# A change to a kernel

A Trainium2 kernel in raw Bass. Each change is traced through the code before it is run; then its result is given, and at the end why.

## The inputs

From the reference program:

~~~python
D_MODEL = 1024
BATCH = 1
SEQ = 2048
DEPTH = 1
MEM_LEN = 256
SB_HEADS = 4
SB_HEAD_DIM = 128
SB_WIDTH = SB_HEADS * SB_HEAD_DIM
Q_BLOCK = 128
POOL_WINDOWS = (2, 4, 8, 16)
POOL_GROUPS = 4
POOL_GROUP_DIM = 128
POOL_WIDTH = POOL_GROUPS * POOL_GROUP_DIM
LRU_BLOCKS = 8
LRU_BLOCK_DIM = 64
LRU_WIDTH = LRU_BLOCKS * LRU_BLOCK_DIM
CONV_WIDTH = 4
LRU_C = 8.0
XA_HEADS = 4
XA_HEAD_DIM = 128
XA_WIDTH = XA_HEADS * XA_HEAD_DIM
N_BRANCH = 4
BRANCH_WIDTH = 512
DN_ALPHA = (2 * DEPTH) ** 0.25
DN_BETA = (8 * DEPTH) ** -0.25
LN_EPS = 1e-5
SPLIT_SIZES = (SB_WIDTH, SB_WIDTH, SB_WIDTH, SB_WIDTH, POOL_WIDTH, POOL_WIDTH, LRU_WIDTH, LRU_WIDTH, XA_WIDTH, XA_WIDTH, N_BRANCH * D_MODEL)
IN_WIDTH = 10 * 512 + N_BRANCH * D_MODEL
kernel_name = 'hybrid_stickbreak_pool_rglru_memxattn'
_drawn_inputs = setup_inputs
def setup_inputs(seed: int = 0) -> dict:
    key = jax.random.key(seed)
    ks = jax.random.split(key, 20)
    f32 = jnp.float32
    nrm = lambda k, shape, fan_in, mult=1.0: jax.random.normal(k, shape, f32) * (fan_in ** -0.5) * mult
    x = jax.random.normal(ks[0], (BATCH, SEQ, D_MODEL), f32)
    mem = jax.random.normal(ks[1], (BATCH, MEM_LEN, D_MODEL), f32)
    w_in = nrm(ks[2], (DEPTH, D_MODEL, IN_WIDTH), D_MODEL)
    w_pool = nrm(ks[3], (DEPTH, POOL_GROUPS, POOL_GROUP_DIM, POOL_GROUP_DIM), POOL_GROUP_DIM)
    pool_scale = 1.0 + 0.02 * jax.random.normal(ks[4], (DEPTH, POOL_WIDTH), f32)
    conv_w = nrm(ks[5], (DEPTH, CONV_WIDTH, LRU_WIDTH), CONV_WIDTH)
    conv_b = 0.01 * jax.random.normal(ks[6], (DEPTH, LRU_WIDTH), f32)
    w_rg = nrm(ks[7], (DEPTH, LRU_BLOCKS, LRU_BLOCK_DIM, LRU_BLOCK_DIM), LRU_BLOCK_DIM)
    b_rg = 0.01 * jax.random.normal(ks[8], (DEPTH, LRU_WIDTH), f32)
    w_ig = nrm(ks[9], (DEPTH, LRU_BLOCKS, LRU_BLOCK_DIM, LRU_BLOCK_DIM), LRU_BLOCK_DIM)
    b_ig = 0.01 * jax.random.normal(ks[10], (DEPTH, LRU_WIDTH), f32)
    a_c = jax.random.uniform(ks[11], (DEPTH, LRU_WIDTH), f32, minval=0.9, maxval=0.999)
    sig = a_c ** (1.0 / LRU_C)
    lru_L = jnp.log(sig) - jnp.log1p(-sig)
    w_mem_kv = nrm(ks[12], (DEPTH, D_MODEL, 2 * XA_WIDTH), D_MODEL)
    w_branch = nrm(ks[13], (DEPTH, N_BRANCH, BRANCH_WIDTH, D_MODEL), BRANCH_WIDTH, DN_BETA)
    w_out = nrm(ks[14], (DEPTH, D_MODEL, D_MODEL), D_MODEL, DN_BETA)
    ln_g = 1.0 + 0.02 * jax.random.normal(ks[15], (DEPTH, D_MODEL), f32)
    ln_b = 0.02 * jax.random.normal(ks[16], (DEPTH, D_MODEL), f32)
    return {'x': x, 'mem': mem, 'w_in': w_in, 'w_pool': w_pool, 'pool_scale': pool_scale,
            'conv_w': conv_w, 'conv_b': conv_b, 'w_rg': w_rg, 'b_rg': b_rg, 'w_ig': w_ig, 'b_ig': b_ig,
            'lru_L': lru_L, 'w_mem_kv': w_mem_kv, 'w_branch': w_branch, 'w_out': w_out,
            'ln_g': ln_g, 'ln_b': ln_b}
def setup_inputs(seed=0):
    import zlib
    import numpy as np
    out = dict(_drawn_inputs(seed))
    spreads = {}
    factors = {'mem': 6.048,
     'pool_scale': 200.0,
     'conv_b': 200.0,
     'b_rg': 200.0,
     'b_ig': 200.0,
     'w_mem_kv': 5.701,
     'ln_g': 23.431,
     'ln_b': 23.421,
     'conv_w': 25.984,
     'w_rg': 64.0,
     'w_ig': 37.592,
     'lru_L': 44.536}
    for name, (base, spread) in spreads.items():
        noise = np.random.default_rng([zlib.crc32(name.encode()), seed]).standard_normal(out[name].shape)
        drawn = base * np.exp(spread * noise) if base else spread * noise
        out[name] = __import__('jax').numpy.asarray(drawn.astype(out[name].dtype))
    for name, factor in factors.items():
        out[name] = (out[name] * factor).astype(out[name].dtype)
    return out
~~~

## The kernel

This version passes the check below. Parts that the changes do not touch are left out, as marked.

~~~python
from contextlib import ExitStack
import concourse.bass as bass
from concourse import mybir
F32 = mybir.dt.float32
F32R = mybir.dt.float32r
ALU = mybir.AluOpType
ACT = mybir.ActivationFunctionType
AX_X = mybir.AxisListType.X
P = 128
SEQ = 2048
D = 1024
MEM = 256
HALVES = 2
T = SEQ // HALVES
C = 512
# ... lines 16 to 47 left out
PLAIN = {B11: (0, 0), B11 + 1: (2, 0), B21: (4, 0), B21 + 1: (6, 0), B22: (4, 1), B22 + 1: (6, 1)}
PLACE = (0, 1, 2, 3, 8, 9, 4, 5, 6, 7, 10, 11, 12, 13)
SUM_ORDER = ((T1, T1 + 1, T3, T3 + 1, T2, T2 + 1, T4, T4 + 1), (T3, T3 + 1, T1, T1 + 1, T2, T2 + 1, T4, T4 + 1))
# ... lines 51 to 57 stand in the diff
LEAD = 4
def wait_if(engine, semaphore, count):
    if count > 0:
        engine.wait_ge(semaphore, count)
def steps_of(half):
    out = []
    for c in range(NC):
        own = half * NC + c
        for k in range(own, -1, -1):
            for j in range(BLOCKS):
                out.append((c, k, j, C - P * (j + 1) if k == own else 0, k == own, k == 0))
    return out
STEPS = [steps_of(h) for h in range(HALVES)]
NS = [len(s) for s in STEPS]
ENDS = [[max(i for i, step in enumerate(s) if step[0] == c) for c in range(NC)] for s in STEPS]
ND = NC * BLOCKS
def first_step(half, h):
    return half * HEADS * NS[0] + h * NS[half]
def first_group(half, h):
    return first_step(half, h) // BLOCKS
def diagonals(half, h, s):
    return (half * HEADS + h) * ND + sum(step[4] for step in STEPS[half][:s + 1])
def filling(half, h):
    g0 = half * PAIRS
# ... lines 82 to 90 stand in the diff
    part = sum(share_of(half, t) for t in range(min(s + 1, NS[half] + TAIL)))
    made = 2 * LEAD + (n - 2 * LEAD) * part // whole
# ... lines 93 to 95 left out
def stage_of(g):
    l = g % PAIRS
    for name, first, n in (("head", 0, 0), ("merge", M0, 0), ("pool", POOL0, 1), ("merge", M1, 1), ("lru", LRU0, 2),
                           ("merge", M2, 2), ("xa", XA0, 3), ("merge", M3, 3)):
        if l >= first:
            found = name, n, l - first
    return found
def build(nc, xt, xrow, memt, w8, w4, wgate, wpool, prm, cst, ln_g, ln_b, out):
    with ExitStack() as ctx:
        base = (nc.sbuf_base + 31) // 32 * 32
        KIB = 1024
        def at(name, kib, shape, dt=F32):
            return nc.alloc_sbuf_tensor_at(name, [P] + shape, dt, offset=base + int(kib * KIB))
        def sem(name):
            return ctx.enter_context(nc.semaphore(name))
        XBH = [at(f"XBH{b}", 8 * PLACE[b], [2, C], F32R) for b in range(NU)]
        XBL = [at(f"XBL{b}", 8 * PLACE[b] + 4, [2, C], F32R) for b in range(NU)]
# ... lines 113 to 117 left out
        R = 148
        RC = R + 71.25
        Y = [at(f"Y{h}", R + k, [T]) for h, k in enumerate((20, 24, 12, 16))]
        YL = [at(f"YL{h}", R + k, [T], F32R) for h, k in enumerate((20, 24, 12, 16))]
        B = R + 48.03125
# ... lines 123 to 132 stand in the diff
        LHALO = at("LHALO", RC + 2.46875, [KB, 4])
        PHALO = at("PHALO", RC + 2.53125, [KB, HALO])
        SM = at("SM", RC + 2.78125, [32])
        SM2 = at("SM2", RC + 2.90625, [64])
        STATS = at("STATS", RC + 3.15625, [TB, 12])
        ST = [at(f"ST{i}", R + 4 * i, [T]) for i in range(3)]
        STL = [at(f"STL{i}", R + 4 * i, [T], F32R) for i in range(3)]
        KHT = [at(f"KHT{i}", R + 12 + 4 * i, [T], F32R) for i in range(2)]
# ... lines 141 to 153 stand in the diff
        PS = [at(f"PS{i}", R + 32 + 4.0625 * i, [HALO + T]) for i in range(2)]
        PLH = at("PLH", R + 40.125, [T], F32R)
        PLL = at("PLL", R + 44.125, [T], F32R)
# ... lines 157 to 159 left out
        WPH = at("WPH", R + 2, [HEADS, P], F32R)
        WPL = at("WPL", R + 28, [HEADS, P], F32R)
# ... lines 162 to 164 left out
        XC = [at(f"XC{i}", R + 32 + 4 * i, [T]) for i in range(2)]
# ... lines 166 to 168 left out
        WGR = at("WGR", R + 68.25, [2, P])
        XQH = at("XQH", R + 32, [T], F32R)
        PR = [at(f"PR{c}", R + 36 + 4 * c, [C // P, MEM]) for c in range(NC)]
        PTH = [at(f"PTH{c}", R + k, [MEM // P, C], F32R) for c, k in enumerate((44, 60.25))]
        PTL = [at(f"PTL{c}", R + k, [MEM // P, C], F32R) for c, k in enumerate((0, 64.25))]
        XQL = at("XQL", R + 48, [T], F32R)
        XQR = at("XQR", R + 48, [T])
        AG = [at(f"AG{i}", R + 52 + 4 * i, [T]) for i in range(2)]
        KM = [at(f"KM{i}", R + 68.25 + i, [MEM], F32R) for i in range(2)]
        VM = [at(f"VM{i}", R + k, [MEM // P, P], F32R) for i, k in enumerate((70.25, 28))]
        WO = [[at(f"WO{i}H", 32 * i, [KD, C], F32R), at(f"WO{i}L", 32 * i + 16, [KD, C], F32R)] for i in range(2)]
        MERGED = at("MERGED", 64, [FT, T])
        MH = [at(f"MH{i}", 96 + 4 * i, [KD, P], F32R) for i in range(2)]
        ML = [at(f"ML{i}", 104 + 4 * i, [KD, P], F32R) for i in range(2)]
# ... lines 183 to 189 left out
        MW = at("MW", 32, [MEM_TILES, KD, P])
        MRAW = at("MRAW", R + 8, [KD, MEM])
# ... lines 192 to 195 left out
        pk_v = nc.dram_tensor("pk_v", (HEADS, P, SEQ // P, 2, P), F32).ap()
# ... lines 197 to 203 left out
        Z0, Z1, JX, ACC, OB = bank("Z0"), bank("Z1"), bank("JX"), bank("ACC"), bank("OB")
        ZB, TB_ = [Z0, Z1], [JX, ACC]
        BR = [[Z0, Z1], [ACC, OB]]
        KBANK = [ACC, OB, JX, J[2]]
        ROWS = J + [JX, Z0, Z1, ACC, OB]
        w_raw, w_hi, s_raw = [sem(f"w_raw{i}") for i in range(2)], sem("w_hi"), sem("s_raw")
        a_lo, s_lo, t_lo = sem("a_lo"), sem("s_lo"), sem("t_lo")
        pr_done, cp_done, ad_done = sem("pr_done"), sem("cp_done"), sem("ad_done")
        x_in, t_raw, x_hi, x_lo = [sem(f"x_in{i}") for i in range(KD // 2)], sem("t_raw"), sem("x_hi"), sem("x_lo")
        big_raw = [sem(f"big_raw{k}") for k in range(FT)]
        c_in, c_made, exp_l, small = sem("c_in"), sem("c_made"), sem("exp_l"), sem("small")
        m_in = [sem(f"m_in{i}") for i in range(2)]
        mk_hi, mk_kept = sem("mk_hi"), sem("mk_kept")
# ... lines 217 to 227 stand in the diff
        branch_done, gate_sig, mu_done, merged = sem("branch_done"), sem("gate_sig"), sem("mu_done"), sem("merged")
        m_kept, mb_in, m_back = [sem(f"m_kept{i}") for i in range(2)], [sem(f"mb_in{i}") for i in range(2)], sem("m_back")
        pw_in, pw_hi, pw_lo = sem("pw_in"), sem("pw_hi"), sem("pw_lo")
        pl_f, pl_hi, pl_lo, mix_done = sem("pl_f"), sem("pl_hi"), sem("pl_lo"), sem("mix_done")
        gw_in, xc_act, xc_f = sem("gw_in"), sem("xc_act"), sem("xc_f")
        gates_done, l_sig, l_act = sem("gates_done"), sem("l_sig"), sem("l_act")
        l_var, l_root = sem("l_var"), sem("l_root")
        km_back, vm_back, xq_hi, xq_lo = sem("km_back"), sem("vm_back"), sem("xq_hi"), sem("xq_lo")
        sc_done, pt_hi, mx_done, ex_done = sem("sc_done"), sem("pt_hi"), sem("mx_done"), sem("ex_done")
        nm_done, tr_done, pt_done, xo_done = sem("nm_done"), sem("tr_done"), sem("pt_done"), sem("xo_done")
        wo_hi = sem("wo_hi")
        wo_dve, wo_pool = sem("wo_dve"), sem("wo_pool")
        mt_hi, mt_lod, mt_lop = sem("mt_hi"), sem("mt_lod"), sem("mt_lop")
        row_done, row_free, stat_done = sem("row_done"), sem("row_free"), sem("stat_done")
        xr_in, ln_in, var_done, std_done = [sem(f"xr_in{i}") for i in range(3)], sem("ln_in"), sem("var_done"), sem("std_done")
        inv_done, scaled, o_ready, o_rest = sem("inv_done"), sem("scaled"), sem("o_ready"), sem("o_rest")
        o_out = [sem(f"o_out{i}") for i in range(3)]
# ... lines 245 to 247 left out
        S_END = [first_step(half, HEADS) for half in range(HALVES)]
        G_END = [first_group(half, HEADS) for half in range(HALVES)]
        def y_count(half, n, h=KB):
            return half * NB * KB * NC + (n * KB + h) * NC
        def f_count(half, n, f=FT):
            return (half * NB + n) * FT + f
        def add_count(half, n, f=FT):
# ... lines 255 to 285 left out
        def _(sp):
# ... lines 287 to 312 left out
            def keep_values(g):
                half, h = g // PAIRS, g % PAIRS // 2
                hh = half * HEADS + h
                for part, of in enumerate((STL[(hh + 2) % 3], STL[(hh + 1) % 3])):
                    sp.wait_ge(v_blk, 2 * hh + 2)
                    sp.dma_start(pk_v[h, :, half * TB:(half + 1) * TB, part, :],
                                 of[:].bitcast(F32).rearrange("p (b m) -> p b m", m=P)).then_inc(v_kept, 16)
            def load_k(half, h, i):
                n, k = first_group(half, h) + i, STEPS[half][BLOCKS * i][1]
                if i == 0:
# ... lines 323 to 335 stand in the diff
                if i == 1 and l + 1 < PAIRS and g != PAIRS:
                    load_w(g + 1, 1)
# ... lines 338 to 350 left out
            def attention(half, h):
                ns, fill = NS[half], filling(half, h)
                for g, i in fill[:filled(half, h, -1)]:
                    piece(g, i)
                for s in range(ns + TAIL + 1):
                    if BLOCKS <= s and s % BLOCKS == 0 and s + BLOCKS < ns:
                        load_k(half, h, s // BLOCKS + 1)
                    if s in (ns, ns + 1) and h + 1 < HEADS:
                        load_k(half, h + 1, s - ns)
# ... lines 360 to 369 stand in the diff
            def load_merged(half, n, f):
                if f < 2:
# ... lines 372 to 550 left out
        def _(pe):
            def pass3(to, w, x, first):
                (wh, wl), (xh, xl) = w, x
                nc.tensor.matmul(to, wh, xh, start=first, stop=True, skip_group_check=True)
                nc.tensor.matmul(to, wh, xl, start=False, stop=True, skip_group_check=True)
                return nc.tensor.matmul(to, wl, xh, start=False, stop=True, skip_group_check=True)
            def block_product(to, w, w0, b, first, ks):
                for k in ks:
                    mm = pass3(to[:], (w[0][:, w0 + k, :], w[1][:, w0 + k, :]), (XBH[b][:, k, :], XBL[b][:, k, :]),
                               first and k == 0)
                return mm
            ONE, SUMMED, TWO = (WH1, WL1), (WHS, WLS), (WH2, WL2)
            def piece(g, i, ks=(0, 1)):
# ... lines 564 to 596 left out
                mm = block_product(to, w, w0 + i % 2 * 2, i, i in (0, 2, 4, 12), ks)
                if ks[-1] == 0:
                    return
                if i % 2:
                    mm.then_inc(pr_done, 1)
                if l < 2 * HEADS and l % 2 and i in (10, 12):
                    turn(g, 0 if i == 10 else 1)
            def turn(g, part):
# ... lines 605 to 610 left out
                for j in range(4):
                    mm = nc.tensor.transpose(c[:, j * P:(j + 1) * P], v[:, (4 * part + j) * P:(4 * part + j + 1) * P],
                                             IDENT[:])
                mm.then_inc(v_tr, 1)
# ... lines 615 to 619 left out
            for h in range(HEADS):
                pe.wait_ge(big_raw[h], 16)
                for k in range(KD):
                    if h == 0 and k % (KD // 2) == 0:
                        pe.wait_ge(m_in[2 * k // KD], 16)
                    mm = nc.tensor.matmul(KBANK[h][:, 0:MEM], MW[:, h, k, :], MRAW[:, k, :], start=k == 0,
                                          stop=k == KD - 1)
                mm.then_inc(mk_done, 1)
            def memory_all_values():
                for k in range(HEADS, MEM_TILES):
                    pe.wait_ge(big_raw[k], 16)
                for m in range(MEM // P):
                    to = BR[0][m][:].rearrange("p (h d) -> p h d", h=HEADS)
                    for k in range(KD):
                        mm = nc.tensor.matmul(to, MRAW[:, k, m * P:(m + 1) * P], MW[:, HEADS:, k, :], start=k == 0,
                                              stop=k == KD - 1)
                    mm.then_inc(mv_done, 1)
                pe.wait_ge(c_made, CONSTANTS)
            def scores(half, h, s):
                gs = first_step(half, h) + s
                c, k, j, a, diag, end = STEPS[half][s]
                n = gs // BLOCKS
# ... lines 642 to 645 left out
                    wait_if(pe, row_free, 2 * TB * half)
                if j == 0:
# ... lines 648 to 679 stand in the diff
                    piece(g, i)
                for s in range(ns + TAIL + 1):
# ... lines 682 to 688 stand in the diff
                        turned(half, h, s - TURN)
            def branch(half, n, i):
                for p in range(2):
# ... lines 692 to 694 left out
                    for k in range(KB):
                        if f == 0:
                            pe.wait_ge(y_lo, (half * NB + n) * KB + k + 1)
                        for m, (w, y) in enumerate(((BH, YH), (BH, YL), (BL, YH))):
                            for c in range(NC):
                                mm = nc.tensor.matmul(BR[p][c][:], w[p][:, k, :], y[k][:, c * C:(c + 1) * C],
                                                      start=(k == 0 and m == 0), stop=(k == KB - 1 and m == 2))
                    mm.then_inc(branch_done, 1)
# ... lines 703 to 710 left out
            def mixing(half, h):
# ... lines 712 to 715 left out
                for c in range(NC):
                    s = slice(c * C, (c + 1) * C)
                    mm = pass3([Z0, Z1][c][:], (WPH[:, h, :], WPL[:, h, :]), (PLH[:, s], PLL[:, s]), True)
                mm.then_inc(mix_done, 1)
            def gates(half, h):
# ... lines 721 to 726 left out
                for r in range(2):
                    for c in range(NC):
                        s = slice(c * C, (c + 1) * C)
                        mm = nc.tensor.matmul(BR[r][c][:], WGR[:, r, :], XC[h % 2][:, s], start=True, stop=True)
                    mm.then_inc(gates_done, 1)
            def memory_scores(half, h):
# ... lines 733 to 738 left out
                for c in range(NC):
                    if c:
                        wait_if(pe, y_f, y_count(half, 3, h))
                    for t in range(C // P):
                        q = slice(c * C + t * P, c * C + (t + 1) * P)
                        to = BR[c][t // 2][:, (t % 2) * MEM:(t % 2 + 1) * MEM]
                        mm = pass3(to, (XQH[:, q], XQL[:, q]), (KM[0][:], KM[1][:]), True)
                        if t % 2:
                            mm.then_inc(sc_done, 1)
            def memory_turned(half, h):
                hh = half * HEADS + h
                for c in range(NC):
                    pe.wait_ge(nm_done, 4 * (NC * hh + c + 1))
                    for m in range(MEM // P):
                        for t in range(C // P):
                            mm = nc.tensor.transpose(BR[c][m][:, t * P:(t + 1) * P], PR[c][:, t, m * P:(m + 1) * P],
                                                     IDENT[:])
                        mm.then_inc(tr_done, 1)
            def memory_values(half, h):
# ... lines 758 to 760 left out
                for c in range(NC):
                    for m in range(MEM // P):
                        mm = pass3(BR[1][c][:], (VM[0][:, m, :], VM[1][:, m, :]), (PTH[c][:, m, :], PTL[c][:, m, :]), m == 0)
                    mm.then_inc(xo_done, 1)
            for half in range(HALVES):
# ... lines 766 to 782 left out
                def part_of(t, part, ks):
                    to = ROWS[(2 * t + part) % 8]
                    for k in ks:
                        mm = pass3(to[:], (MH[t % 2][:, k, :], ML[t % 2][:, k, :]), (WO[part][0][:, k, :],
# ... lines 787 to 818 left out
        def _(act):
# ... lines 820 to 823 left out
            def first_tile(g):
# ... lines 825 to 828 left out
                nc.scalar.copy(WH1[:], RAW[0][:]).then_inc(w_hi, 1)
            def sums_of(g, second):
                act.wait_ge(s_raw, 4 * g + (4 if second else 2))
                wait_if(act, pr_done, PRODUCTS * (g - 1) + (6 if second else 4))
                k = slice(8, 16) if second else slice(0, 8)
                nc.scalar.copy(WHS[:, k, :], SR[:, k, :]).then_inc(w_hi, 1)
            def second_tile(g):
                act.wait_ge(w_raw[1], 16 * (g + 1))
                wait_if(act, pr_done, PRODUCTS * g)
                nc.scalar.copy(WH2[:], RAW[1][:, 4:8, :]).then_inc(w_hi, 1)
# ... lines 839 to 843 left out
            def room(g, p):
# ... lines 845 to 858 left out
                elif kind == "merge" and n == 0:
                    if i == 0:
                        act.wait_ge(q_kept, 16 * HEADS * (half + 1))
                        act.wait_ge(k_kept, 32 * HEADS * (half + 1))
# ... lines 863 to 869 stand in the diff
                        act.wait_ge(xo_done, NC * HEADS * (half + 1))
                    if n == 1 and i:
# ... lines 872 to 895 left out
            def shared(g, p, c, bank, made):
                act.wait_ge(pr_done, PRODUCTS * g + made)
                nc.scalar.copy(dest(g)[p][:, c * C:(c + 1) * C], J[(g + bank) % 2][:]).then_inc(cp_done, 1)
# ... lines 899 to 940 left out
            def silu_of(half, n, h, g, raw):
                wait_if(act, branch_done, f_count(half, n - 1) if n else half * NB * FT)
                act.wait_ge(ad_done, 4 * g + 4)
                nc.scalar.activation(Y[h if n else 2 + h % 2][:], raw, ACT.Tanh, scale=0.5).then_inc(sig, 1)
            def unit_hi(half, u):
# ... lines 946 to 965 left out
                nc.scalar.copy(hi, raw).then_inc(x_hi, 1)
            def keys_of(h):
                act.wait_ge(mk_done, h + 1)
                nc.scalar.copy(KMA[0][:, h, :], KBANK[h][:, 0:MEM]).then_inc(mk_hi, 1)
# ... lines 970 to 980 left out
            for dst, col, n in ((IDENT, C_ID, P), (NEVER, C_NEVER, P)):
                nc.scalar.copy(dst[:], CRAW[:, col:col + n]).then_inc(c_made, 1)
            nc.scalar.copy(COUNT[:].rearrange("p a b -> p (a b)"), CRAW[:, C_CNT:C_ALL]).then_inc(c_made, 1)
            unit_hi(0, 4)
            unit_hi(0, 5)
            def shares(half, h, s):
                gs = first_step(half, h) + s
                c, k, j, a, diag, end = STEPS[half][s]
# ... lines 989 to 1011 stand in the diff
                wait_if(act, z_done, first_step(half, h))
                if h == 0:
# ... lines 1014 to 1017 left out
            def split_queries(half, h):
# ... lines 1019 to 1021 left out
                nc.scalar.mul(QH[:], QR[:], SCALE).then_inc(q_hi, 1)
            def attention(half, h):
                ns, fill = NS[half], filling(half, h)
                split_queries(half, h)
                if h == 0:
                    table(SET_SIGMOID)
                act.wait_ge(k_kept, 32 * (half * HEADS + h + 1))
                silu_of(half, 0, h, half * PAIRS + 2 * h + 1, ST[(half * HEADS + h) % 3][:])
# ... lines 1030 to 1039 stand in the diff
                        for g, i in fill[filled(half, h, s - 2):filled(half, h, s - 1)]:
                            piece(g, i)
            def split_b(half, n, f):
                act.wait_ge(b_raw[f % 2], 16 * (f_count(half, n, f) // 2 + 1))
                wait_if(act, branch_done, f_count(half, n, f) - 1)
                if f < 2 and n == 0:
                    act.wait_ge(z_done, S_END[half])
# ... lines 1047 to 1050 left out
                nc.scalar.copy(BH[f % 2][:], BRAW[f % 2][:]).then_inc(b_hi, 1)
            def gate(g, p):
                act.wait_ge(ad_done, 4 * g + 2 + 2 * p)
                d = dest(g)[p]
                nc.scalar.activation(d, d, ACT.Tanh, scale=0.5).then_inc(gate_sig, 1)
            def split_y(half, n, heads=range(KB)):
# ... lines 1057 to 1063 left out
                for h in heads:
                    nc.scalar.copy(YH[h][:], Y[h][:]).then_inc(y_hi, 1)
            def split_out(half, k):
                act.wait_ge(big_raw[k], 16 * (half + 2))
                act.wait_ge(pr_done, PRODUCTS * PAIRS * (half + 1))
                nc.scalar.copy(WO[k // 4][0][:, :, (k % 4) * P:(k % 4 + 1) * P], OR[k][:]).then_inc(wo_hi, 1)
# ... lines 1070 to 1272 left out
        def _(dve):
# ... lines 1274 to 1384 left out
            def first_sums(second):
                a11, a12, a21, a22 = RAW[0][:, 0:4], RAW[0][:, 4:8], RAW[1][:, 0:4], RAW[1][:, 4:8]
                if not second:
# ... lines 1388 to 1390 left out
                    V_.tensor_tensor(SR[:, 4:8], SR[:, 0:4], a11, ALU.subtract).then_inc(s_raw, 1)
                    dve.wait_ge(s_raw, 2)
                    V_.tensor_tensor(SR[:, 8:12], a12, SR[:, 4:8], ALU.subtract).then_inc(s_raw, 1)
                else:
                    V_.tensor_tensor(SR[:, 12:16], a11, a21, ALU.subtract).then_inc(s_raw, 1)
# ... lines 1396 to 1415 left out
            link(V_.tensor_scalar(SM[:, KB:2 * KB], L, -1.0, None, ALU.mult))
            link(V_.tensor_tensor(SM[:, 0:KB], SM[:, KB:2 * KB], L, ALU.max))
            def decay_rates():
# ... lines 1419 to 1423 left out
                link(V_.tensor_tensor(t, e, r, ALU.mult))
                link(V_.tensor_tensor(u, t, t, ALU.mult))
                link(V_.memset(acc, 1.0 / 19.0))
                for k in range(17, 0, -2):
                    link(V_.tensor_tensor(acc, acc, u, ALU.mult))
                    link(V_.tensor_scalar(acc, acc, 1.0 / k, None, ALU.add))
                link(V_.tensor_tensor(acc, acc, t, ALU.mult))
                link(V_.tensor_scalar(acc, acc, -2.0 * LRU_C, None, ALU.mult))
                link(V_.tensor_scalar(e, L, 0.0, LRU_C, ALU.min, ALU.mult))
                link(V_.tensor_tensor(PRM[:, :, P_NSP], acc, e, ALU.add))
                link(V_.tensor_scalar(PRM[:, :, P_NSPH], PRM[:, :, P_NSP], 0.5, None, ALU.mult))
                link(V_.tensor_scalar(PRM[:, :, P_BR:P_BI + 1], PRM[:, :, P_BR:P_BI + 1], 0.5, None, ALU.mult))
                link(V_.memset(HSTATE[:], 0.0))
            def masked(half, h, s):
# ... lines 1438 to 1459 stand in the diff
                y = Y[2 + h % 2][:, c * C:(c + 1) * C]
                V_.tensor_tensor(y, OB[:], y, ALU.mult).then_inc(y_f, 1)
            def rest_queries(half, h):
                dve.wait_ge(q_hi, half * HEADS + h + 1)
                V_.scalar_tensor_tensor(QL[:], QR[:], SCALE, QH[:].bitcast(F32), ALU.mult, ALU.subtract
                                        ).then_inc(q_lo, 1)
            def attention(half, h):
                ns, fill = NS[half], filling(half, h)
                rest_queries(half, h)
                if h:
                    output(half, h - 1, 1)
                silu(half, 0, h, ST[(half * HEADS + h) % 3][:])
                for g, i in fill[:filled(half, h, -1)]:
                    piece(g, i)
                for s in range(ns + TAIL + 1):
                    if 1 <= s <= ns:
                        remainder(half, h, s - 1)
                    if s < ns and STEPS[half][s][4]:
                        masked(half, h, s)
                    if 0 <= s - TURN - 1 < ns:
                        turned_lo(half, h, s - TURN - 1)
                    if s == ENDS[half][0] + TAIL + 1:
# ... lines 1482 to 1485 left out
            def gated(half, n, f):
# ... lines 1487 to 1490 left out
                for c in range(NC):
                    s = slice(c * C, (c + 1) * C)
                    to = GT[f % 4][:, s] if n else MB[f % 2][:, s]
                    mm = V_.scalar_tensor_tensor(to, GT[f % 4][:, s], 1.0, BR[f % 2][c][:], ALU.add, ALU.mult)
                mm.then_inc(mu_done, 1)
# ... lines 1496 to 1503 left out
            def rest_y(half, n, heads=range(KB)):
                for h in heads:
                    dve.wait_ge(y_hi, (half * NB + n) * KB + h + 1)
                    V_.tensor_tensor(YL[h][:], Y[h][:], YH[h][:].bitcast(F32), ALU.subtract).then_inc(y_lo, 1)
# ... lines 1508 to 1575 left out
            def convolve(half, h):
                xc, LU = XC[h % 2], LU_[h % 2]
                dve.wait_ge(xc_act, 3 * (half * HEADS + h) + 3)
                for j in range(1, TAPS):
                    mm = V_.scalar_tensor_tensor(xc[:], LU[:, 1 + j:1 + j + T], PRM[:, h, j:j + 1], xc[:], ALU.mult,
# ... lines 1581 to 1652 left out
            def residual(half, t, part):
# ... lines 1654 to 1656 left out
                V_.scalar_tensor_tensor(RES[t % 3][:, s], RES[t % 3][:, s], ROWS_UP * ALPHA, ROWS[(2 * t + part) % 8][:],
                                        ALU.mult, ALU.add).then_inc(row_free, 1)
# ... lines 1659 to 1669 left out
            def normed(half, t):
# ... lines 1671 to 1675 left out
                V_.scalar_tensor_tensor(RES[t % 3][:, 0:n], RES[t % 3][:, 0:n], ln[:, L_INV:L_INV + 1], LNB[:, 0:n],
                                        ALU.mult, ALU.add).then_inc(o_ready, 1)
            for half in range(HALVES):
# ... lines 1679 to 1692 left out
                else:
# ... lines 1694 to 1696 left out
                    def memory_values_rest():
                        for m in range(MEM // P):
                            dve.wait_ge(mk_hi, HEADS + m + 1)
                            V_.tensor_tensor(VMA[1][:, :, m, :], BR[0][m][:].rearrange("p (h d) -> p h d", h=HEADS),
                                             VMA[0][:, :, m, :].bitcast(F32), ALU.subtract).then_inc(mv_free, 1)
                    pair(g0, {1: lambda: [unit_lo(0, u) for u in (8, 9)],
                              5: lambda: [unit_lo(0, u) for u in (10, 11, 12, 13)], 9: memory_values_rest})
                    pair(g0 + 1)
# ... lines 1705 to 1711 stand in the diff
                if half == 0:
                    decay_rates()
# ... lines 1714 to 1766 left out
        def _(pool):
            G_ = nc.gpsimd
            def rest_of_first(g):
                pool.wait_ge(w_hi, 4 * g + 1)
                pool.wait_ge(a_lo, g)
                G_.tensor_tensor(WL1[:], RAW[0][:], WH1[:].bitcast(F32), ALU.subtract).then_inc(a_lo, 1)
            def sum_raw(g, j):
# ... lines 1774 to 1779 left out
                G_.tensor_tensor(SR[:, 4 * j:4 * j + 4], a, b, op).then_inc(s_raw, 1)
            def rest_of_sums(g, second, parts=(0, 1)):
# ... lines 1782 to 1784 left out
                for part in parts:
                    k = slice(8 * second + 4 * part, 8 * second + 4 * part + 4)
                    low = G_.tensor_tensor(WLS[:, k, :], SR[:, k, :], WHS[:, k, :].bitcast(F32), ALU.subtract)
# ... lines 1788 to 1817 left out
                    if i in after:
                        after[i]()
# ... lines 1820 to 1830 stand in the diff
                    piece(g, i)
                for s in range(ns + TAIL + 1):
                    if 1 <= s <= ns:
# ... lines 1834 to 1837 left out
            def rest_b(half, n, f):
                pool.wait_ge(b_hi, f_count(half, n, f) + 1)
                if n == 0 and f < 2:
                    pool.wait_ge(pv_done, 2 * G_END[half])
                G_.tensor_tensor(BL[f % 2][:], BRAW[f % 2][:], BH[f % 2][:].bitcast(F32), ALU.subtract).then_inc(b_lo, 1)
            def add(half, f):
# ... lines 1844 to 1846 left out
                G_.tensor_tensor(MERGED[:, f, :], MB[f % 2][:], GT[f % 4][:], ALU.add).then_inc(merged, 1)
# ... lines 1848 to 1870 left out
            def pooled(half, h):
                pool.wait_ge(pl_hi, half * HEADS + h + 1)
                G_.tensor_tensor(PLL[:], PS[POOL_OUT[h]][:, HALO:], PLH[:].bitcast(F32), ALU.subtract).then_inc(pl_lo, 1)
            def pool_weights(half):
                pool.wait_ge(pw_hi, half + 1)
                G_.tensor_tensor(WPL[:], WPR[:], WPH[:].bitcast(F32), ALU.subtract).then_inc(pw_lo, 1)
            def rest_out(half, k):
# ... lines 1878 to 1880 left out
                G_.tensor_tensor(lo, OR[k][:], hi.bitcast(F32), ALU.subtract).then_inc(wo_pool, 1)
# ... lines 1882 to 1967 left out
~~~

## The check

Each version is built for the chip and then run in the instruction-level simulator with its race detector on. The run must end, and the outputs must be finite and agree with the reference within bounds. A version can fail by a data race, a semaphore race, a deadlock, NaN or inf, wrong values, a read of memory that it has not written, or a refusal by the build. The simulator fills memory that was never written with NaN and refuses most reads of bytes that still belong to an earlier tile.

## Change 1, to the kernel above

~~~diff
--- before.py
+++ after.py
@@ -51,7 +51,7 @@
 HI_ORDER = ((0, 1, 2, 3, 4, 5, 10, 11, 6, 7, 8, 9, 12, 13), (4, 5, 0, 1, 10, 11, 2, 3, 6, 7, 8, 9, 12, 13))
 LO_ORDER = ((0, 1, 2, 3, 4, 5, 6, 7, 8, 9, 10, 11, 12, 13), (4, 5, 0, 1, 2, 3, 6, 7, 8, 9, 10, 11, 12, 13))
 BLOCKS = C // P
-NW, NV = 3, 3
+HALF = C // 2
 KEPT = 4
 LAST = 768
 TURN, TAIL = 2, 4
@@ -82,9 +82,9 @@
     pairs = [g0 + 2 * h + 2, g0 + 2 * h + 3] if h + 1 < HEADS else [g0 + M0]
     return [(g, i) for g in pairs for i in range(PIECES)]
 def with_values(s):
-    return s >= TAIL and (s - TAIL) % BLOCKS == BLOCKS - 1
+    return s >= TAIL and (s - TAIL) % 2 == 1
 def share_of(half, s):
-    return 0 if with_values(s) else 2 if half and (s < TURN or s >= NS[half]) else 1
+    return 1 if with_values(s) else 4 if half else 2
 def halves_filled(half, h, s):
     n = 2 * PIECES * (2 if h + 1 < HEADS else 1)
     whole = sum(share_of(half, t) for t in range(NS[half] + TAIL))
@@ -123,10 +123,8 @@
         BRAW = [at(f"BRAW{i}", B + 2 * i, [KB, P]) for i in range(2)]
         BH = [at(f"BH{i}", B + 4 + 2 * i, [KB, P], F32R) for i in range(2)]
         BL = [at(f"BL{i}", B + 8 + 2 * i, [KB, P], F32R) for i in range(2)]
-        IDENT = at("IDENT", RC, [P])
-        NEVER = at("NEVER", RC + 0.5, [P])
-        LEFT = at("LEFT", RC + 1, [2, BLOCKS])
-        ONE = at("ONE", RC + 1.0625, [1])
+        IDENT = at("IDENT", RC + 1, [P])
+        NEVER = at("NEVER", RC + 1.5, [P])
         COUNT = at("COUNT", RC + 2, [len(WINDOWS), HALO])
         PRM = at("PRM", RC + 2.25, [KB, P_ALL])
         HSTATE = at("HSTATE", RC + 2.40625, [KB])
@@ -141,13 +139,13 @@
         QH = at("QH", R + 20, [T], F32R)
         QL = at("QL", R + 24, [T], F32R)
         QR = at("QR", R + 24, [T])
-        REST = at("REST", R + 28, [NW, C + 2])
-        GR = [REST[:, i, 0:C + 1] for i in range(NW)]
-        W = [at(f"W{i}", R + 34.03125 + 2 * i, [C]) for i in range(NW)]
-        WTH = at("WTH", R + 40.03125, [BLOCKS, C], F32R)
+        SHARE = [at(f"SHARE{i}", R + 28 + 2 * i, [C]) for i in range(2)]
+        REST = at("REST", R + 32, [BLOCKS, C + 2])
+        WTH = at("WTH", R + 40.03125, [2, BLOCKS, HALF], F32R)
         KC = [at(f"KC{i}", R + 48.03125 + 4 * i, [2, C], F32R) for i in range(2)]
-        WTL = at("WTL", R + 56.03125, [BLOCKS, C], F32R)
-        VC = [at(f"VC{i}", R + 64.03125 + 2 * i, [2, 2, P], F32R) for i in range(NV)]
+        KEEP = at("KEEP", R + 56.03125, [2, C + 2])
+        WTL = at("WTL", R + 60.0625, [2, BLOCKS, HALF], F32R)
+        VC = at("VC", R + 68.0625, [BLOCKS, 2, P], F32R)
         GT = [ST[1], ST[2], ST[0], at("GT3", R + 28, [T])]
         YH = [at(f"YH{h}", R + k, [T], F32R) for h, k in enumerate((40, 32, 36, 44))]
         MB = [at(f"MB{i}", R + 60.25 + 4 * i, [T]) for i in range(2)]
@@ -217,11 +215,11 @@
         mk_done, mk_free, mv_done, mv_free = sem("mk_done"), sem("mk_free"), sem("mv_done"), sem("mv_free")
         q_kept, k_kept, v_kept, y_kept = sem("q_kept"), sem("k_kept"), sem("v_kept"), sem("y_kept")
         k_hi, k_lo, q_in, q_hi, q_lo = sem("k_hi"), sem("k_lo"), sem("q_in"), sem("q_hi"), sem("q_lo")
-        k_in, v_in = [sem(f"k_in{i}") for i in range(2)], [sem(f"v_in{i}") for i in range(NV)]
+        k_in, v_in = [sem(f"k_in{i}") for i in range(2)], sem("v_in")
         y_back = sem("y_back")
         v_tr, v_hi, v_blk = sem("v_tr"), sem("v_hi"), sem("v_blk")
         z_done, z_masked, rest_done, share_done = sem("z_done"), sem("z_masked"), sem("rest_done"), sem("share_done")
-        scan_done, w_done, left_done, one_made = sem("scan_done"), sem("w_done"), sem("left_done"), sem("one_made")
+        scan_done, w_done, ones_made = sem("scan_done"), sem("w_done"), sem("ones_made")
         wt_done, wt_hi, wt_lo, pv_done = sem("wt_done"), sem("wt_hi"), sem("wt_lo"), sem("pv_done")
         sig, sil, y_f, y_hi, y_lo = sem("sig"), sem("sil"), sem("y_f"), sem("y_hi"), sem("y_lo")
         b_raw, b_hi, b_lo = [sem(f"b_raw{i}") for i in range(2)], sem("b_hi"), sem("b_lo")
@@ -323,13 +321,12 @@
                     sp.wait_ge(k_kept, 32 * (half * HEADS + h + 1))
                 wait_if(sp, z_done, BLOCKS * (n - 1))
                 sp.dma_start(KC[n % 2][:].bitcast(F32), pk_k[h, :, k ^ 1]).then_inc(k_in[n % 2], 16)
-            def load_v(half, h, i, u):
-                n, k = 2 * (first_group(half, h) + i) + u, STEPS[half][BLOCKS * i][1]
-                if i == 0 and u == 0:
+            def load_v(half, h, i):
+                n, k = first_group(half, h) + i, STEPS[half][BLOCKS * i][1]
+                if i == 0:
                     sp.wait_ge(v_kept, 32 * (half * HEADS + h + 1))
-                wait_if(sp, pv_done, n - NV + 1)
-                first = BLOCKS * (k ^ 1) + 2 - 2 * u
-                sp.dma_start(VC[n % NV][:].bitcast(F32), pk_v[h, :, first:first + 2]).then_inc(v_in[n % NV], 16)
+                wait_if(sp, pv_done, 2 * n)
+                sp.dma_start(VC[:].bitcast(F32), pk_v[h, :, BLOCKS * (k ^ 1):BLOCKS * (k ^ 1) + BLOCKS]).then_inc(v_in, 16)
             def piece(g, i):
                 half, l = g // PAIRS, g % PAIRS
                 head = l < 2 * HEADS
@@ -360,10 +357,10 @@
                     if s == 1 and h in (1, 2):
                         sp.wait_ge(y_f, y_count(half, 0, h))
                         sp.dma_start(pk_y[h - 1], Y[h + 1][:]).then_inc(y_kept, 16)
-                    if s < ns and s % BLOCKS == 1:
-                        load_v(half, h, s // BLOCKS, 0)
-                    elif 0 < s <= ns and s % BLOCKS == 0:
-                        load_v(half, h, s // BLOCKS - 1, 1)
+                    if s == 1:
+                        load_v(half, h, 0)
+                    elif BLOCKS < s <= ns and s % BLOCKS == 0:
+                        load_v(half, h, s // BLOCKS - 1)
                     if s:
                         for g, i in fill[filled(half, h, s - 2):filled(half, h, s - 1)]:
                             piece(g, i)
@@ -648,32 +645,31 @@
                     pe.wait_ge(k_in[n % 2], 16 * (n // 2 + 1))
                 wait_if(pe, share_done, gs - 1)
                 q = slice(c * C + j * P, c * C + (j + 1) * P)
-                pass3(ZB[gs % 2][:, a:C], (QH[:, q], QL[:, q]), (KC[n % 2][:, 0, a:C], KC[n % 2][:, 1, a:C]), True
+                pass3(ZB[gs % 2][:, 0:C - a], (QH[:, q], QL[:, q]), (KC[n % 2][:, 0, a:C], KC[n % 2][:, 1, a:C]), True
                       ).then_inc(z_done, 1)
             def turned(half, h, s):
                 gs = first_step(half, h) + s
                 c, k, j, a, diag, end = STEPS[half][s]
                 pe.wait_ge(w_done, gs + 1)
                 wait_if(pe, wt_lo, gs - 1)
-                for b in range(j + 1 if diag else BLOCKS):
-                    at_ = C - P * (b + 1)
-                    mm = nc.tensor.transpose(TB_[gs % 2][:, b * P:(b + 1) * P], W[gs % NW][:, at_:at_ + P], IDENT[:])
+                n = C - a
+                for b in range(n // P):
+                    w = REST[:, j, n - P * (b + 1):n - P * b]
+                    mm = nc.tensor.transpose(TB_[gs % 2][:, b * P:(b + 1) * P], w, IDENT[:])
                 mm.then_inc(wt_done, 1)
             def values(half, h, i):
-                n = first_group(half, h) + i
-                c, k, j, a, diag, end = STEPS[half][BLOCKS * i]
-                if diag:
+                n, gp = first_group(half, h) + i // 2, 2 * first_group(half, h) + i
+                c, k, j, a, diag, end = STEPS[half][2 * i]
+                if diag and j == 0:
                     wait_if(pe, y_f, y_count(half, 0, h) + c)
-                pe.wait_ge(wt_lo, BLOCKS * (n + 1))
-                for b in range(BLOCKS):
-                    u, q = 2 * n + b // 2, P * b if diag else 0
-                    if b % 2 == 0:
-                        pe.wait_ge(v_in[u % NV], 16 * (u // NV + 1))
-                    v = VC[u % NV]
-                    mm = pass3(OB[:, q:C], (v[:, 1 - b % 2, 0, :], v[:, 1 - b % 2, 1, :]),
-                               (WTH[:, b, q:C], WTL[:, b, q:C]), diag and b == 0)
-                    if b % 2:
-                        mm.then_inc(pv_done, 1)
+                pe.wait_ge(wt_lo, 2 * (gp + 1))
+                pe.wait_ge(v_in, 16 * (n + 1))
+                blocks = j + 2 if diag else BLOCKS
+                for b in range(blocks):
+                    q = P if diag and b == j + 1 else 0
+                    mm = pass3(OB[:, j * P + q:j * P + HALF], (VC[:, BLOCKS - 1 - b, 0, :], VC[:, BLOCKS - 1 - b, 1, :]),
+                               (WTH[:, gp % 2, b, q:HALF], WTL[:, gp % 2, b, q:HALF]), diag and b == 0)
+                mm.then_inc(pv_done, 1)
             def attention(half, h):
                 ns, fill = NS[half], filling(half, h)
                 for g, i in fill[:filled(half, h, -1)]:
@@ -682,7 +678,7 @@
                     if s < ns:
                         scores(half, h, s)
                     if with_values(s) and s < ns + TAIL:
-                        values(half, h, (s - TAIL) // BLOCKS)
+                        values(half, h, (s - TAIL) // 2)
                     for k in range(halves_filled(half, h, s - 1), halves_filled(half, h, s)):
                         piece(*fill[k // 2], (k % 2,))
                     if 0 <= s - TURN < ns:
@@ -863,7 +859,7 @@
                         act.wait_ge(v_kept, 32 * HEADS * (half + 1))
                         act.wait_ge(sil, half * NB * KB + HEADS)
                     elif p:
-                        act.wait_ge(left_done, S_END[half])
+                        act.wait_ge(w_done, S_END[half])
                 elif kind == "merge":
                     gates_read(half, n - 1, 2 * i + p + 4)
                     if n == 3 and i:
@@ -989,23 +985,19 @@
                 act.wait_ge(z_done, gs + 1)
                 if diag:
                     act.wait_ge(z_masked, diagonals(half, h, s))
-                wait_if(act, left_done, gs - NW + 1)
-                if diag:
-                    act.wait_ge(one_made, 1)
-                else:
-                    act.wait_ge(left_done, gs - BLOCKS + 1)
-                nc.scalar.copy(GR[gs % NW][:, a:a + 1], ONE[:] if diag else LEFT[:, (gs // BLOCKS - 1) % 2, j:j + 1])
-                nc.scalar.activation(GR[gs % NW][:, a + 1:C + 1], ZB[gs % 2][:, a:C], ACT.Sigmoid, scale=-1.0
+                n = C - a
+                wait_if(act, scan_done, gs - 1)
+                nc.scalar.activation(KEEP[:, gs % 2, 1:n + 1], ZB[gs % 2][:, 0:n], ACT.Sigmoid, scale=-1.0
                                      ).then_inc(rest_done, 1)
-                wait_if(act, wt_done, gs - NW + 1)
-                nc.scalar.activation(W[gs % NW][:, a:C], ZB[gs % 2][:, a:C], ACT.Sigmoid).then_inc(share_done, 1)
+                wait_if(act, w_done, gs - 1)
+                nc.scalar.activation(SHARE[gs % 2][:, 0:n], ZB[gs % 2][:, 0:n], ACT.Sigmoid).then_inc(share_done, 1)
             def turned_hi(half, h, s):
                 gs = first_step(half, h) + s
                 c, k, j, a, diag, end = STEPS[half][s]
                 n = j + 1 if diag else BLOCKS
                 act.wait_ge(wt_done, gs + 1)
-                wait_if(act, pv_done, 2 * (gs // BLOCKS))
-                nc.scalar.copy(WTH[:, 0:n, j * P:(j + 1) * P], TB_[gs % 2][:, 0:n * P].rearrange("p (b q) -> p b q", q=P)
+                wait_if(act, pv_done, gs // 2 - 1)
+                nc.scalar.copy(WTH[:, gs // 2 % 2, 0:n, j % 2 * P:(j % 2 + 1) * P], TB_[gs % 2][:, 0:n * P].rearrange("p (b q) -> p b q", q=P)
                                ).then_inc(wt_hi, 1)
             def load_queries(half, h):
                 act.wait_ge(q_kept, 16 * (half * HEADS + h + 1))
@@ -1030,10 +1022,10 @@
                 for g, i in fill[:filled(half, h, -1)]:
                     piece(g, i)
                 for s in range(ns + TAIL + 1):
+                    if 0 <= s - TURN - 1 < ns:
+                        turned_hi(half, h, s - TURN - 1)
                     if s < ns:
                         shares(half, h, s)
-                    if 0 <= s - TURN - 1 < ns:
-                        turned_hi(half, h, s - TURN - 1)
                     if s == ns and h + 1 < HEADS:
                         load_queries(half, h + 1)
                     if s:
@@ -1438,22 +1430,27 @@
                 gs = first_step(half, h) + s
                 a = STEPS[half][s][3]
                 dve.wait_ge(z_done, gs + 1)
-                z = ZB[gs % 2][:, a:a + P]
+                z = ZB[gs % 2][:, 0:P]
                 V_.tensor_tensor(z, z, NEVER[:], ALU.add).then_inc(z_masked, 1)
             def remainder(half, h, s):
                 gs = first_step(half, h) + s
                 c, k, j, a, diag, end = STEPS[half][s]
                 dve.wait_ge(rest_done, gs + 1)
-                g = GR[gs % NW][:, a + 1:C + 1]
-                V_.tensor_tensor_scan(g, g, g, GR[gs % NW][:, a:a + 1], ALU.mult, ALU.min).then_inc(scan_done, 1)
+                n, before = C - a, C - STEPS[half][s - BLOCKS][3]
+                if first_step(half, h) == 0 and s < 2:
+                    dve.wait_ge(ones_made, 1)
+                wait_if(dve, wt_done, gs - BLOCKS + 1)
+                g = KEEP[:, gs % 2, 0:n + 1]
+                V_.tensor_tensor_scan(REST[:, j, 0:n + 1], g, g, 1.0 if diag else REST[:, j, before:before + 1], ALU.mult,
+                                      ALU.min).then_inc(scan_done, 1)
             def turned_lo(half, h, s):
                 gs = first_step(half, h) + s
                 c, k, j, a, diag, end = STEPS[half][s]
-                n, q = j + 1 if diag else BLOCKS, slice(j * P, (j + 1) * P)
+                n, p, q = j + 1 if diag else BLOCKS, gs // 2 % 2, slice(j % 2 * P, (j % 2 + 1) * P)
                 dve.wait_ge(wt_hi, gs + 1)
-                wait_if(dve, pv_done, 2 * (gs // BLOCKS))
-                V_.tensor_tensor(WTL[:, 0:n, q], TB_[gs % 2][:, 0:n * P].rearrange("p (b q) -> p b q", q=P),
-                                 WTH[:, 0:n, q].bitcast(F32), ALU.subtract).then_inc(wt_lo, 1)
+                wait_if(dve, pv_done, gs // 2 - 1)
+                V_.tensor_tensor(WTL[:, p, 0:n, q], TB_[gs % 2][:, 0:n * P].rearrange("p (b q) -> p b q", q=P),
+                                 WTH[:, p, 0:n, q].bitcast(F32), ALU.subtract).then_inc(wt_lo, 1)
             def output(half, h, c):
                 dve.wait_ge(pv_done, 2 * (first_group(half, h) + (ENDS[half][c] + 1) // BLOCKS))
                 dve.wait_ge(sil, half * NB * KB + h + 1)
@@ -1705,7 +1702,7 @@
                 dve.wait_ge(mk_kept, 64)
                 dve.wait_ge(c_made, CONSTANTS)
                 if half == 0:
-                    V_.memset(ONE[:], 1.0).then_inc(one_made, 1)
+                    V_.memset(KEEP[:, :, 0:1], 1.0).then_inc(ones_made, 1)
                 for h in range(HEADS):
                     attention(half, h)
                 output(half, HEADS - 1, 1)
@@ -1820,11 +1817,11 @@
             def weights(half, h, s):
                 gs = first_step(half, h) + s
                 c, k, j, a, diag, end = STEPS[half][s]
-                n, r, w = gs // BLOCKS, GR[gs % NW], W[gs % NW]
+                n = C - a
                 pool.wait_ge(share_done, gs + 1)
                 pool.wait_ge(scan_done, gs + 1)
-                G_.tensor_tensor(w[:, a:C], w[:, a:C], r[:, a:C], ALU.mult).then_inc(w_done, 1)
-                G_.tensor_copy(LEFT[:, n % 2, j:j + 1], r[:, C:C + 1]).then_inc(left_done, 1)
+                w = REST[:, j, 0:n]
+                G_.tensor_tensor(w, w, SHARE[gs % 2][:, 0:n], ALU.mult).then_inc(w_done, 1)
             def attention(half, h):
                 ns, fill = NS[half], filling(half, h)
                 for g, i in fill[:filled(half, h, -1)]:
~~~

### Trace

Step 1. The diff in order.
- Constants: NW and NV go, `HALF = C // 2` = 256 arrives. `with_values` is true at s = 5, 7, 9 and so on. `share_of` is reweighted.
- Layout: IDENT and NEVER move to RC+1 and RC+1.5; LEFT and ONE go. SHARE, REST `[BLOCKS, C+2]`, WTH and WTL `[2, BLOCKS, HALF]`, KEEP `[2, C+2]` and one VC replace GR, W and the old WTH, WTL and VC.
- Semaphores: `v_in` becomes single, `left_done` and `one_made` go, `ones_made` arrives.
- SP: `load_v` is per group, at s = 1, 8, 12 and so on.
- PE: `scores` packs into columns 0:C-a, `turned` reads REST, and `values` runs per pair of steps on half of OB.
- ACT: a merge wait becomes `w_done`; `shares`, `turned_hi` and their order change.
- DVE: `masked`, `remainder`, `turned_lo` and the memset change.
- Pool: `weights` multiplies into REST and drops the LEFT copy.

Step 2. Do the new buffers overlap? Offsets in KiB from R:
- SHARE 28 to 32, and REST 32 to 40.03125 (4·514·4 = 8224 bytes).
- WTH to 48.03125, and KC to 56.03125.
- KEEP 56.03125 plus 4112 bytes, ending at 60.046875.
- WTL 60.0625 to 68.0625, and VC to 72.0625.
- IDENT at 71.25+1 = 72.25, NEVER to 73.25, and COUNT at 73.25.

Nothing collides within the attention phase. Across phases, BL (B+8 = R+56.03125, 4 KiB), AG[1] (R+56) and VM[0] (R+70.25) share bytes with KEEP and VC. Step 8 returns to KEEP.

Step 3. Are KEEP and SHARE reused safely? ACT writes `KEEP[:, gs % 2, 1:n + 1]` after `wait_if(act, scan_done, gs - 1)`, so the scan of gs-2 has ended. SHARE waits `w_done, gs - 1`, the multiply of gs-2. At gs = 2 both ask for 1. These two lines close it.

Step 4. Is the carry in REST right? The scan of gs writes `REST[:, j, 0:n + 1]` and waits `wt_done, gs - BLOCKS + 1`, so step gs-4 (same j) has been transposed. That transpose waited on `w_done`, which waited on `scan_done`. For half 0, c=1, step 8 (k=0, j=0), `before` = C - 384 = 128: the column after the diagonal width, which Pool's `w[..., 0:n]` leaves alone. For diagonal steps the start is 1.0, so the negative index s-4 goes unused. The transpose columns n-P(b+1) match the old offsets less a. The carry is sound provided column 0 of KEEP is 1.

Step 5. Do the pair slots and VC keep up? Steps 0 and 1 use WTH slot 0, steps 2 and 3 slot 1, and steps 4 and 5 slot 0 again. `turned_hi` of gs = 4 waits `pv_done` ≥ 1, raised by `values(0)` at PE trip 5. ACT runs that copy in trip 7, so no cycle appears. The last pair runs at s = ns+3, inside `s < ns + TAIL`. `load_v` of group n waits `pv_done` 2n, two increments per group, and `values` waits `v_in` 16(n+1), with one load in flight at a time. For half 0, n=1 loads at SP trip 8, after `values(1)` at PE trip 7; PE trip 9 consumes it. The counts close. The filling pieces depend on lines left out.

Step 6. Does `values` read unwritten WTH? For the diagonal with j=0, blocks = 2: b=0 reads 0:256, where steps 0 and 1 both wrote block 0; b=1 reads P:256, written by step 1. With j=2, b=3 reads only the second half, which step 3 wrote. Nothing unwritten is read. VC index `BLOCKS - 1 - b` equals the old position.

Step 7. Does accumulation in OB survive? All of OB for one c is one bank of 512 fp32 columns. The call is `pass3(OB[:, j * P + q:j * P + HALF], ..., diag and b == 0)`, and `pass3` starts with `start=first`. For c=1 of half 0:
- Pair i=2 (k=1, diagonal, j=0): start=True, then accumulating into columns 0:256.
- Pair i=3 (k=1, diagonal, j=2): start=True again, on columns 256:512.
- Pair i=4 (k=0, j=0): start=False on columns 0:256, meant to add.

The Trainium skill's PSUM page states that a first matmul clears the written bits of the whole 2 KiB bank on the quadrants it writes, whichever bytes it targets. So the start of i=3 clears the bits of columns 0:256 while leaving their data. At i=4 the first matmul finds clear bits and overwrites, setting them; the rest of i=4 adds. The diagonal contribution of queries 0 to 255 is lost.

Could a later line restore it? `output` only multiplies OB by y, and nothing else printed writes OB in between. The old form started once per chunk, on `OB[:, q:C]` with q = 0 at b=0, covering the bank. For c=0 of half 0 there is no off-diagonal group, so it escapes. Chunk c=1 of half 0 and both chunks of half 1 lose the diagonal contribution of their queries 0 to 255, which carries the nearest keys. No semaphore is involved, and the result stays finite.

Step 8. Does column 0 of KEEP stay 1? `V_.memset(KEEP[:, :, 0:1], 1.0)` runs only under `if half == 0`. ACT writes columns from 1 on. KEEP[0] column 0 sits at R+56.03125, the first word of BL[0]; KEEP[1] column 0 is 2056 bytes on, 8 bytes into BL[1]. `rest_b` writes BL in every merge of half 0, before half 1's attention. The removed ONE lay in the constant area, so one memset sufficed there. In half 1 the scan therefore begins with a leftover value v instead of 1: its first output is min(v·start, v), and the whole product is carried from it. This is a second fault, finite and certain, in half 1.

Step 9. Remaining places. `rest_b` waits `pv_done` 2·G_END; that implies all `wt_lo`, hence all scans, before BL overwrites KEEP. GT3 over SHARE waits `w_done, S_END[half]`, after Pool's last read. The load that puts VM over VC stands in lines left out. VC's later load follows `v_kept` of half 1, itself behind PE turns issued after half 0's `memory_values`. Operands are legal: Pool touches SBUF only, and the scan's scalar is a [P,1] SBUF column starting on the same partition as its inputs.

Step 10. Weighing. Waits and slots hold where printed, so no race or deadlock is found. Two certain value faults stand: the second start in OB (met first, in half 0, c=1) and the lost ones in KEEP during half 1. Both give finite numbers on every schedule, and they spoil the first branch over most of the rows. The forecast is wrong values.

Verdict before the run: it gives wrong values (chance of passing: 3 in 100).

### Result

The version read memory that it had not written, or went out of bounds.

~~~text
RuntimeError: Attempt to read data for sbuf tensor KEEP_135 (id: 92) accessed memory that's potentially conflicting with
  - XRAW3_214 (line 108, 
~~~

## Trying a fix

Step 8 found this: the single memset of KEEP column 0, here under likely left-out XRAW3 bytes. The message is cut after line 108; 135 and id 92 belong to KEEP. Both columns need ones each half, once `rest_done` proves the bytes free. Step 7's second OB start is mended too.

~~~diff
--- before.py
+++ after.py
@@ -669,5 +669,5 @@
                     q = P if diag and b == j + 1 else 0
                     mm = pass3(OB[:, j * P + q:j * P + HALF], (VC[:, BLOCKS - 1 - b, 0, :], VC[:, BLOCKS - 1 - b, 1, :]),
-                               (WTH[:, gp % 2, b, q:HALF], WTL[:, gp % 2, b, q:HALF]), diag and b == 0)
+                               (WTH[:, gp % 2, b, q:HALF], WTL[:, gp % 2, b, q:HALF]), diag and j == 0 and b == 0)
                 mm.then_inc(pv_done, 1)
             def attention(half, h):
@@ -1438,6 +1438,7 @@
                 dve.wait_ge(rest_done, gs + 1)
                 n, before = C - a, C - STEPS[half][s - BLOCKS][3]
-                if first_step(half, h) == 0 and s < 2:
-                    dve.wait_ge(ones_made, 1)
+                if h == 0 and s < 2:
+                    V_.memset(KEEP[:, gs % 2, 0:1], 1.0).then_inc(ones_made, 1)
+                    dve.wait_ge(ones_made, 2 * half + s + 1)
                 wait_if(dve, wt_done, gs - BLOCKS + 1)
                 g = KEEP[:, gs % 2, 0:n + 1]
@@ -1702,6 +1703,4 @@
                 dve.wait_ge(mk_kept, 64)
                 dve.wait_ge(c_made, CONSTANTS)
-                if half == 0:
-                    V_.memset(KEEP[:, :, 0:1], 1.0).then_inc(ones_made, 1)
                 for h in range(HEADS):
                     attention(half, h)
~~~

The first two scans of each half now follow a fresh memset of their KEEP column; `ones_made` reaches 1 to 4. ACT has already written the adjacent columns, so earlier users should be finished. In OB, only the pair with j = 0 starts the bank, and the j = 2 pair finds clear bits and overwrites before adding. No buffer grows. The remaining risk is VC or SHARE against tiles in left-out lines, or a bank rule applied differently. Chance of passing: 77 in 100.

The patched version passed the check.

The run confirms the KEEP repair under this check, though the patched version was not run on a chip. The patch cures the fault. It gives up an early memset: two now stand between `rest_done` and the scans. An unconditional memset at its old place, with the wait asked at `h == 0` in both halves and raised to `half + 1`, is another candidate; it was not run, and whether the bytes are free at that place rests on left-out lines. The OB hunk was not tested alone and is not proven. That `rest_done` shows the bytes free rests partly on left-out lines.

## Why change 1 failed

The check's rule decides: most reads of bytes that belong to another tensor, this scan's among them, are refused until those bytes are written again through the tensor that is read. The message names `KEEP` and `XRAW3`, but neither the column nor the half. Of the patch's lines, only the memsets and their wait concern `KEEP`, so the refused read was of its column 0; that it fell in half 1 is inferred from `if half == 0`, since the placing of `XRAW3` is left out. On a chip, by the code, a leftover value would replace 1 as the scan's first factor (not run). Before the change, `ONE` lay at RC+1.0625, apart from the phase buffers printed, so one memset served both halves.

The trace in hindsight. Step 8 found the missing refresh, but ended with "a second fault, finite and certain". It assumed that the stale word would be read as a number. The check's own text refuses most reads of bytes that still belong to an earlier tile, and the overlap with `BL` that step 8 had computed was enough to expect that.

Step 7 called the loss from the second start in OB certain, from the rule in the Trainium skill's PSUM page. By that rule it holds for a chip, but no run shown tests it: the failing run stopped at a refused read, and the patched version changed OB and KEEP together. The pass settles nothing about the chip.

Step 10 said of both faults that they "give finite numbers on every schedule". For KEEP this was false under the check, since the run was refused, and the forecast of wrong values went with it.

To carry over. When a constant moves from reserved space into a buffer whose bytes other phases reuse, check that it is rewritten after each such reuse and before its next read; under this check most reads of bytes that still belong to another tensor are refused, so expect a refusal there rather than a wrong value.
